# A change to a kernel

A Trainium2 kernel in Tile. Each change is traced through the code before it is run; then its result is given, and at the end why.

## The inputs

From the reference program:

~~~python
D_MODEL = 1024
BATCH = 1
SEQ = 512
DEPTH = 2
MIX_WIDTH = D_MODEL
CONV_A_WIDTH = MIX_WIDTH // 4
DIFF_WIDTH = MIX_WIDTH // 2
CONF_WIDTH = MIX_WIDTH - CONV_A_WIDTH - DIFF_WIDTH
N_DIFF_HEADS = 4
DIFF_HEAD_DIM = DIFF_WIDTH // (2 * N_DIFF_HEADS)
DIFF_V_DIM = 2 * DIFF_HEAD_DIM
SHORT_CONV_K = 3
CONF_CONV_K = 31
ROPE_THETA = 10000.0
Q_BLOCK = 128
FFN_HIDDEN = -(-8 * D_MODEL // (3 * 256)) * 256
RMS_EPS = 1e-6
LN_EPS = 1e-5
IN_SPLITS = [CONV_A_WIDTH, CONV_A_WIDTH, CONV_A_WIDTH,
             DIFF_WIDTH, DIFF_WIDTH, DIFF_WIDTH,
             2 * CONF_WIDTH]
IN_WIDTH = sum(IN_SPLITS)
kernel_name = "hybrid_shortconv_diffattn_conformer"
_drawn_inputs = setup_inputs
def setup_inputs(seed: int = 0) -> dict:
    key = jax.random.key(seed)
    ks = iter(jax.random.split(key, 32))
    f32 = jnp.float32
    def nrm(shape, scale):
        return jax.random.normal(next(ks), shape, f32) * scale
    x = jax.random.normal(next(ks), (BATCH, SEQ, D_MODEL), f32)
    offsets = jax.random.randint(next(ks), (BATCH, 1), 0, 1024, dtype=jnp.int32)
    positions = offsets + jnp.arange(SEQ, dtype=jnp.int32)[None, :]
    return {
        "x": x,
        "positions": positions,
        "mix_norm_g": 1.0 + nrm((DEPTH, D_MODEL), 0.02),
        "w_in": nrm((DEPTH, D_MODEL, IN_WIDTH), D_MODEL ** -0.5),
        "short_conv_w": nrm((DEPTH, SHORT_CONV_K, CONV_A_WIDTH), SHORT_CONV_K ** -0.5),
        "glu_b": nrm((DEPTH, 2 * CONF_WIDTH), 0.02),
        "conf_dw_w": nrm((DEPTH, CONF_CONV_K, CONF_WIDTH), CONF_CONV_K ** -0.5),
        "conf_dw_b": nrm((DEPTH, CONF_WIDTH), 0.02),
        "conf_ln_g": 1.0 + nrm((DEPTH, CONF_WIDTH), 0.02),
        "conf_ln_b": nrm((DEPTH, CONF_WIDTH), 0.02),
        "lam_q1": nrm((DEPTH, DIFF_HEAD_DIM), 0.1),
        "lam_k1": nrm((DEPTH, DIFF_HEAD_DIM), 0.1),
        "lam_q2": nrm((DEPTH, DIFF_HEAD_DIM), 0.1),
        "lam_k2": nrm((DEPTH, DIFF_HEAD_DIM), 0.1),
        "diff_subln_g": 1.0 + nrm((DEPTH, DIFF_V_DIM), 0.02),
        "w_out": nrm((DEPTH, MIX_WIDTH, D_MODEL), MIX_WIDTH ** -0.5),
        "ffn_norm_g": 1.0 + nrm((DEPTH, D_MODEL), 0.02),
        "w_gate": nrm((DEPTH, D_MODEL, FFN_HIDDEN), D_MODEL ** -0.5),
        "w_up": nrm((DEPTH, D_MODEL, FFN_HIDDEN), D_MODEL ** -0.5),
        "w_down": nrm((DEPTH, FFN_HIDDEN, D_MODEL), FFN_HIDDEN ** -0.5),
        "final_norm_g": 1.0 + nrm((D_MODEL,), 0.02),
    }
def setup_inputs(seed=0):
    import zlib
    import numpy as np
    out = dict(_drawn_inputs(seed))
    spreads = {}
    factors = {'glu_b': 5.753,
     'conf_dw_b': 3.065,
     'conf_ln_g': 6.194,
     'conf_ln_b': 6.331,
     'lam_k1': 2.804,
     'diff_subln_g': 4.198,
     'ffn_norm_g': 3.298,
     'final_norm_g': 2.954}
    for name, (base, spread) in spreads.items():
        noise = np.random.default_rng([zlib.crc32(name.encode()), seed]).standard_normal(out[name].shape)
        drawn = base * np.exp(spread * noise) if base else spread * noise
        out[name] = __import__('jax').numpy.asarray(drawn.astype(out[name].dtype))
    for name, factor in factors.items():
        out[name] = (out[name] * factor).astype(out[name].dtype)
    return out
~~~

## The kernel

This version passes the check below.

~~~python
import functools
import math
from contextlib import ExitStack
import numpy as np
import concourse.bass as bass
import concourse.tile as tile
from concourse import mybir
from concourse._compat import with_exitstack
F32 = mybir.dt.float32
F32R = mybir.dt.float32r
I32 = mybir.dt.int32
AF = mybir.ActivationFunctionType
ALU = mybir.AluOpType
AX = mybir.AxisListType
PSUM = bass.MemoryType.PSUM
D = 1024
S = 512
L = 2
P = 128
KC = D // P
FF = 2816
FC = FF // P
FH = FC // 2
HD = 64
K3 = 3
K31 = 31
RMS_EPS = 1e-6
LN_EPS = 1e-5
QS = HD ** -0.5
NEG = -3.0e38
RQ = 0.375 * -0.5
UNITS = 96
KL = 4
FIN_POOL = [[0, 1, 2, 3, 4], [0, 1]]
C_MIXG, C_FFNG, C_SC, C_GLUB, C_DW, C_DWB, C_LNG, C_LNB, C_SUB = 0, 8, 16, 22, 26, 88, 90, 92, 94
C_LAYER = 95
C_FING = L * C_LAYER
C_INV = C_FING + 8
C_MISC = C_INV + 1
NCV = C_MISC + 1
YORDER = [0, 2, 3, 1, 4, 5, 6, 7]
YA, YB, YC = 3, 4, 6
OPEN = 7
DONE = [0, 1, 7, 2, 3, 4, 5, 6]
MAGIC = 12582912.0
TWO_PI = 6.283185307179586
def _parts():
    def cut(v, bits):
        e = math.floor(math.log2(abs(v)))
        q = 2.0 ** (e - bits + 1)
        return math.floor(v / q) * q
    p1 = cut(TWO_PI, 12)
    p2 = cut(TWO_PI - p1, 12)
    p3 = float(np.float32(TWO_PI - p1 - p2))
    return p1, p2, p3
@with_exitstack
def trunk(ctx, tc, xT, pos, wu, cv, lamv, cst, out):
    nc = tc.nc
    V, A, G, T = nc.vector, nc.scalar, nc.gpsimd, nc.tensor
    def pool(name, bufs, **kw):
        return ctx.enter_context(tc.tile_pool(name=name, bufs=bufs, **kw))
    cp = pool("cp", 1)
    pw = pool("pw", 7)
    ph = pool("ph", 8)
    py = pool("py", 4)
    pv = pool("pv", 3)
    pk = pool("pk", 2)
    pt = pool("pt", 6)
    pc = pool("pc", 4)
    pe = pool("pe", 4)
    sm = pool("sm", 4)
    acc = pool("acc", 2, space=PSUM)
    sc = pool("sc", 2, space=PSUM)
    tp = pool("tp", 1, space=PSUM)
    av = pool("av", 1, space=PSUM)
    cvt = cp.tile([P, NCV], F32, name="cvt")
    x = [cp.tile([P, S], F32, name=f"x{k}") for k in range(KC)]
    wraw = {}
    wtiles = {}
    nwt = [0]
    AHEAD = 7 - 1
    lead = [2]
    def load(u):
        if u in wraw or u >= L * UNITS:
            return
        wraw[u] = pw.tile([P, 2, 4 * P], F32, tag="raw", name=f"raw{u}", bufs=3)
        if u:
            eng = G if 4 < u % UNITS < 33 else nc.sync
            eng.dma_start(wraw[u].rearrange("p a b -> p (a b)"), wu[u])
        else:
            for j in range(2):
                nc.sync.dma_start(wraw[u][:, j, :], wu[u, :, 4 * P * j:4 * P * j + 4 * P])
    def prep(i, ahead=True):
        if i >= 2 * L * UNITS or i in wtiles:
            return
        u, half = divmod(i, 2)
        load(u)
        for k in range(1, 2 + half if ahead else 1):
            load(u + k)
        raw = wraw[u][:, half, :]
        t = pw.tile([P, 2, 4 * P], F32R, tag="w", name=f"w{i}")
        wtiles[i] = t
        A.copy(t[:, 0, :], raw)
        if 4 <= u % UNITS < 30 and i % 3:
            A.mul(t[:, 1, :], raw, -1.0)
            G.dma_start(t[:, 1, :], wu[u, :, 4 * P * half:4 * P * half + 4 * P], accum_op=ALU.add)
        else:
            sub = functools.partial(V.tensor_sub, t[:, 1, :], raw, t[:, 0, :].bitcast(F32))
            if ordered[0] and i > 5:
                subs.append(sub)
            else:
                sub()
    subs = []
    ordered = [False]
    def next_half():
        i = nwt[0]
        nwt[0] += 1
        while subs:
            subs.pop(0)()
        for j in range(lead[0] + 1):
            if held and j == lead[0]:
                held.append(i + j)
            else:
                prep(i + j, i + j > 5)
        return wtiles[i]
    held = []
    def release():
        for i in held[1:]:
            prep(i)
        del held[:]
    class Blocks:
        def __init__(self):
            self.n = 4
        def __call__(self):
            if self.n == 4:
                self.t, self.n = next_half(), 0
            c = slice(self.n * P, self.n * P + P)
            self.n += 1
            return self.t[:, 0, c], self.t[:, 1, c]
    block = Blocks()
    def mm3(ps, rh, first, last, w=None):
        hi, lo = w or block()
        T.matmul(ps, lhsT=hi, rhs=rh[:, 0, :], start=first, stop=False)
        T.matmul(ps, lhsT=hi, rhs=rh[:, 1, :], start=False, stop=False)
        T.matmul(ps, lhsT=lo, rhs=rh[:, 0, :], start=False, stop=last)
    def side_by_side(n):
        for k in range(KC - n):
            w = next_half()
            for j in range(4):
                yield k, j, w
        ws = [next_half() for _ in range(n)]
        for j in range(4):
            for k in range(n):
                yield KC - n + k, j, ws[k]
    def four(name):
        ps = [sc.tile([P, 2, S], F32, tag="sc", name=f"{name}{i}") for i in range(2)]
        return [ps[i // 2][:, i % 2, :] for i in range(4)]
    def unit(h, name, ps=None):
        if ps is None:
            ps = acc.tile([P, S], F32, tag="acc", name=name)
        for k in range(KC):
            mm3(ps, h[k], k == 0, k == KC - 1)
        return ps
    consts = {}
    def start():
        nc.sync.dma_start(cvt, cv)
        nc.sync.dma_start(x[0], xT[0])
        load(0)
        nc.sync.dma_start(x[1], xT[1])
        load(1)
        nc.sync.dma_start(x[2], xT[2])
        nc.sync.dma_start(x[3], xT[3])
        load(2)
        nc.sync.dma_start(x[4], xT[4])
        ones_d = cp.tile([P, P], F32, name="ones_d")
        pi = pt.tile([P, P], I32, tag="t", name="posi")
        G.dma_start(pi, pos)
        lv = pt.tile([P, L, 4, HD], F32, tag="t", name="lv")
        G.dma_start(lv, lamv.partition_broadcast(P))
        G.dma_start(ones_d, cst[:, 1, :])
        cs = pt.tile([P, 2, P], F32, tag="t", name="cs")
        G.dma_start(cs, cst[:, 0::2, :])
        warm = sm.tile([P, 1], F32, tag="nm", name="warm")
        V.memset(warm, 0.0)
        A.activation(warm, warm, AF.Sin)
        wz = pt.tile([P, S], mybir.dt.bfloat16, tag="t", name="wz")
        V.memset(wz, 0.0)
        wp = tp.tile([P, S], F32, tag="tp", name="wp")
        for _ in range(10):
            T.matmul(wp, lhsT=wz[:, :P], rhs=wz, start=True, stop=True)
        ones_r = cp.tile([P, P], F32R, name="ones_r")
        idr = cp.tile([P, P], F32R, name="idr")
        maskr = cp.tile([P, P], F32R, name="maskr")
        G.tensor_copy(ones_r, ones_d)
        G.tensor_copy(idr, cs[:, 0, :])
        G.tensor_copy(maskr, cs[:, 1, :])
        consts.update(ones_d=ones_d, ones_r=ones_r, idr=idr, maskr=maskr, ident=idr.bitcast(F32), pi=pi, lv=lv)
    def misc(i):
        return cvt[:, C_MISC + i:C_MISC + i + 1]
    half_pi = misc(0)
    def make_h(k, gcol):
        g = cvt[:, gcol + k:gcol + k + 1]
        h = ph.tile([P, 2, S], F32R, tag="h", name=f"h{k}")
        A.activation(h[:, 0, :], x[k], AF.Copy, scale=g)
        V.scalar_tensor_tensor(h[:, 1, :], x[k], g, h[:, 0, :].bitcast(F32), ALU.mult, ALU.subtract)
        return h
    def add_square(k, run, eng, last=None):
        if run is None:
            run = pt.tile([P, S], F32, tag="t", name="run")
            A.activation(run, x[k], AF.Square)
            return run
        sq = pt.tile([P, S], F32, tag="t", name="sq")
        A.activation(sq, x[k], AF.Square)
        (V if (k == KC - 1 if last is None else last) else eng).tensor_add(run, run, sq)
        return run
    def rsqrt(a, n, key):
        y = sm.tile([P, n], F32, tag=f"rq{key}", name=f"rq{key}", bufs=2)
        t = sm.tile([P, n], F32, tag=f"rt{key}", name=f"rt{key}", bufs=2)
        a2 = sm.tile([P, n], F32, tag=f"ra{key}", name=f"ra{key}", bufs=2)
        V.tensor_scalar(y.bitcast(I32), a.bitcast(I32), -0.5, 1597463007.0, ALU.mult, ALU.add)
        V.tensor_scalar(a2, a, 0.375 ** 2, None, ALU.mult)
        V.tensor_mul(t, a, y)
        V.tensor_mul(t, t, y)
        V.scalar_tensor_tensor(t, t, -10.0 / 3.0, t, ALU.add, ALU.mult)
        V.scalar_tensor_tensor(y, t, 5.0, y, ALU.add, ALU.mult)
        V.tensor_mul(t, a2, y)
        V.tensor_mul(t, t, y)
        V.scalar_tensor_tensor(y, t, -3.0, y, ALU.add, ALU.mult)
        return y
    def scale_of(parts, mul, eps, key, pool, ptag, n=4):
        ps = pool.tile([P, n], F32, tag=ptag, name="ssps")
        for b in range(n):
            for i, t in enumerate(parts):
                T.matmul(ps[:, b:b + 1], lhsT=t[:, b * P:b * P + P], rhs=consts["ones_d"][:, 0:1],
                         start=i == 0, stop=i == len(parts) - 1)
        a = sm.tile([P, n], F32, tag="sca" + key, name="sca", bufs=2)
        V.tensor_scalar(a, ps, mul, eps, ALU.mult, ALU.add)
        y = rsqrt(a, n, key)
        def diag(p, v, dt, tag, eng, **kw):
            dg = p.tile([P, n, P], dt, tag=tag, name="dg", **kw)
            for b in range(n):
                if eng is A:
                    A.activation(dg[:, b, :], consts["ident"], AF.Copy, scale=v[:, b:b + 1])
                else:
                    V.tensor_scalar(dg[:, b, :], consts["ident"], v[:, b:b + 1], None, ALU.mult)
            return dg.rearrange("p a b -> p (a b)")
        V.tensor_scalar(a, y, RQ * D, None, ALU.mult)
        if n < 4:
            dgs = [(diag(pe, a, F32, "at", V, bufs=2), consts["ones_d"])]
        else:
            ah = sm.tile([P, n], F32R, tag="ah" + key, name="ah", bufs=2)
            al = sm.tile([P, n], F32, tag="al" + key, name="al", bufs=2)
            V.tensor_copy(ah, a)
            V.tensor_sub(al, a, ah.bitcast(F32))
            dgs = [(diag(pt, ah.bitcast(F32), F32R, "t", V), consts["ones_r"]), (diag(pt, al, F32R, "t", A), consts["ones_r"])]
        yield y
        pb = pool.tile([P, n * P], F32, tag=ptag, name="rbc")
        for i, (dg, o) in enumerate(dgs):
            T.matmul(pb, lhsT=o, rhs=dg, start=i == 0, stop=i == len(dgs) - 1)
        yield pb
    def make_r(run):
        st = scale_of([run], 1.0, RMS_EPS, "r", tp, "tp")
        y = next(st)
        rT = sm.tile([P, 4], F32, tag="rT", name="rT", bufs=2)
        V.tensor_scalar(rT, y, RQ, None, ALU.mult)
        yield rT
        pb = next(st)
        r = cp.tile([P, S], F32, tag="r", name="r")
        A.copy(r, pb)
        yield r
    def rope_tables():
        p1, p2, p3 = _parts()
        w = pt.tile([P, 3, P], F32, tag="t", name="rt")
        ang, k, kl = (w[:, i, :] for i in range(3))
        kt = pt.tile([P, 3, P], F32R, tag="t", name="kh")
        kh = kt[:, 0, :]
        tab = kt[:, 1:3, :].bitcast(F32)
        cn, sn = tab[:, 0, :], tab[:, 1, :]
        V.tensor_copy(ang, consts["pi"])
        V.tensor_scalar(ang, ang, cvt[:, C_INV:C_INV + 1], None, ALU.mult)
        V.tensor_scalar(k, ang, 1.0 / TWO_PI, MAGIC, ALU.mult, ALU.add)
        V.tensor_scalar(k, k, -MAGIC, None, ALU.add)
        V.tensor_copy(kh, k)
        V.tensor_sub(kl, k, kh.bitcast(F32))
        yield
        for kk, p in ((kh.bitcast(F32), p1), (kl, p1), (kh.bitcast(F32), p2), (kl, p2), (k, p3)):
            V.scalar_tensor_tensor(ang, kk, -p, ang, ALU.mult, ALU.add)
        V.tensor_scalar(ang, ang, 3.1415925, -3.1415925, ALU.min, ALU.max)
        V.scalar_tensor_tensor(kl, ang, -1.0, ang, ALU.mult, ALU.min)
        yield
        A.activation(sn, ang, AF.Sin)
        A.activation(cn, kl, AF.Sin, bias=half_pi)
        dr = tc.dram_tile([32, 2, 4, P], F32, name="tab_dram")
        for b in range(4):
            (G, nc.sync)[b % 2].dma_start(dr[:, :, b, :], tab[32 * b:32 * b + 32, :, :])
        yield dr
    def steps_of(ps, h):
        for k in range(KC):
            mm3(ps, h[k], k == 0, k == KC - 1)
            if k == 2:
                later()
            yield
    pending = []
    def later():
        while pending:
            pending.pop(0)()
    def qk_units(g, kinds, h, cosr, sinr, packs, between):
        for isk in kinds:
            ps = []
            rest = turn_qk(isk, ps, cosr, sinr, packs)
            for i in range(2):
                ps.append(acc.tile([P, S], F32, tag="acc", name="qk"))
                yield from steps_of(ps[i], h)
                between(i)
                next(rest)
    def turn_qk(isk, ps, cosr, sinr, packs):
        t = [pt.tile([P, S], F32, tag="t", name=f"ro{i}") for i in range(4)]
        V.tensor_mul(t[0], ps[0], cosr)
        V.tensor_mul(t[1], ps[0], sinr)
        yield
        V.tensor_mul(t[2], ps[1], sinr)
        V.tensor_mul(t[3], ps[1], cosr)
        V.tensor_sub(t[0], t[0], t[2])
        V.tensor_add(t[1], t[1], t[3])
        if not packs:
            packs += [[pk.tile([P, n, S], F32R, tag=tag, name="p" + tag) for tag, n in (("q", 2), ("k", 4))]
                      for _ in range(2)]
        pending.append(functools.partial(split_and_pack, isk, t, packs))
        yield
    def split_and_pack(isk, t, packs):
        hls = [py.tile([P, 2, S], F32R, tag="yb", name="hl") for _ in range(2)]
        for ab in range(2):
            if isk:
                A.copy(hls[ab][:, 0, :], t[ab])
            else:
                A.mul(hls[ab][:, 0, :], t[ab], QS)
        for ab in range(2):
            o, hl = t[ab], hls[ab]
            if isk:
                V.tensor_sub(hl[:, 1, :], o, hl[:, 0, :].bitcast(F32))
            else:
                V.scalar_tensor_tensor(hl[:, 1, :], o, QS, hl[:, 0, :].bitcast(F32), ALU.mult, ALU.subtract)
        for hh in range(2):
            q, k = packs[hh]
            for ab in range(2):
                hl = hls[ab]
                for m in range(2):
                    src = slice(64 * hh + 32 * m, 64 * hh + 32 * m + 32)
                    for d in range(2):
                        dst = slice(64 * d + 32 * ab, 64 * d + 32 * ab + 32)
                        eng = nc.sync
                        if isk:
                            eng.dma_start(k[dst, 2 * m:2 * m + 2, :].bitcast(F32), hl[src].bitcast(F32))
                        else:
                            eng.dma_start(q[dst, m, :].bitcast(F32), hl[src, d, :].bitcast(F32))
    def values(h, rT, each):
        ws = four("v")
        for n, (k, b, w) in enumerate(side_by_side(1)):
            t = slice(b * P, b * P + P)
            T.matmul(ws[b], lhsT=h[k][:, 0, t], rhs=w[:, 0, :], start=k == 0, stop=False)
            T.matmul(ws[b], lhsT=h[k][:, 0, t], rhs=w[:, 1, :], start=False, stop=False)
            T.matmul(ws[b], lhsT=h[k][:, 1, t], rhs=w[:, 0, :], start=False, stop=k == KC - 1)
            if n == 3:
                later()
            if n % 4 == 3:
                each(n // 4)
        vt = []
        for b in range(4):
            if b % 2 == 0:
                t = pv.tile([P, 2, S], F32, tag="v", name=f"vt{b}")
            A.activation(t[:, b % 2, :], ws[b], AF.Copy, scale=rT[:, b:b + 1])
            vt.append(t[:, b % 2, :])
        return vt
    class Pair:
        def __init__(self, g, packs, vt, nlam, gsub):
            self.g, self.packs, self.vt, self.nlam, self.gsub = g, packs, vt, nlam, gsub
            self.lsum = sm.tile([P, 2, 8], F32, tag="lsum", name="lsum", bufs=2)
            self.ss = sm.tile([P, 8], F32, tag="ss", name="ss", bufs=2)
            self.e, self.at, self.raw = {}, {}, {}
            self.o = None
        def scores(self, b):
            hh, qb = divmod(b, 4)
            q, k = self.packs[hh]
            n = (qb + 1) * P
            qs = slice(qb * P, n)
            ps = sc.tile([P, 2, S], F32, tag="sc", name="ps")
            for m in range(2):
                T.matmul(ps[:, m, :n], lhsT=q[:, m, qs], rhs=k[:, 2 * m, :n], start=True, stop=False)
                T.matmul(ps[:, m, :n], lhsT=q[:, m, qs], rhs=k[:, 2 * m + 1, :n], start=False, stop=False)
                T.matmul(ps[:, m, qs], lhsT=consts["idr"], rhs=consts["maskr"], start=False, stop=True)
            nm = sm.tile([P, 2], F32, tag="nm2", name="nm")
            V.tensor_reduce(nm, ps[:, :, :n], AX.X, ALU.max, negate=True)
            self.e[b] = []
            for m in range(2):
                t = pe.tile([P, S], F32, tag="e", name="e")
                A.activation(t[:, :n], ps[:, m, :n], AF.Exp, bias=nm[:, m:m + 1], accum_out=self.lsum[:, m, b:b + 1])
                self.e[b].append(t)
        def weigh(self, b):
            n = (b % 4 + 1) * P
            e = self.e[b]
            c = sm.tile([P, 1], F32, tag="c", name="c")
            V.reciprocal(c, self.lsum[:, 1, b:b + 1])
            V.tensor_scalar(c, c, self.lsum[:, 0, b:b + 1], self.nlam, ALU.mult, ALU.mult)
            V.scalar_tensor_tensor(e[0][:, :n], e[1][:, :n], c, e[0][:, :n], ALU.mult, ALU.add)
        def turn(self, b):
            n = (b % 4 + 1) * P
            e = self.e.pop(b)[0]
            pT = tp.tile([P, S], F32, tag="tp", name="pT")
            for kb in range(b % 4 + 1):
                ks = slice(kb * P, kb * P + P)
                T.transpose(pT[:, ks], e[:, ks], consts["ident"])
            at = pe.tile([P, S], F32, tag="at", name="at", bufs=2)
            A.copy(at[:, :n], pT[:, :n])
            self.at[b] = at
        def values(self, b):
            hh, qb = divmod(b, 4)
            if qb == 0:
                self.o = av.tile([P, 4, P], F32, tag="av", name="o")
                self.raw[hh] = pe.tile([P, 4, P], F32, tag="os", name="os", bufs=3)
            o = self.o[:, qb, :]
            at = self.at.pop(b)
            es = slice((2 * self.g + hh) * P, (2 * self.g + hh) * P + P)
            for kb in range(qb + 1):
                ks = slice(kb * P, kb * P + P)
                T.matmul(o, lhsT=at[:, ks], rhs=self.vt[kb][:, es], start=kb == 0, stop=kb == qb)
            junk = sm.tile([P, P], mybir.dt.bfloat16, tag="junk", name="junk", bufs=1)
            A.activation(junk, o, AF.Square, accum_out=self.ss[:, b:b + 1])
            A.copy(self.raw[hh][:, qb, :], o)
        def norm(self):
            e1 = sm.tile([P, 8], F32, tag="e1", name="e1", bufs=2)
            l1 = self.lsum[:, 0, :]
            V.scalar_tensor_tensor(e1, l1, RMS_EPS, l1, ALU.mult, ALU.mult)
            V.scalar_tensor_tensor(e1, self.ss, 1.0 / P, e1, ALU.mult, ALU.add)
            y0 = rsqrt(e1, 8, "h")
            for b in range(8):
                o = self.raw[b // 4][:, b % 4, :]
                A.activation(o, o, AF.Copy, scale=y0[:, b:b + 1])
        def finish(self, hh):
            pT = tp.tile([P, S], F32, tag="tp", name="oT")
            for qb in range(4):
                T.transpose(pT[:, qb * P:qb * P + P], self.raw[hh][:, qb, :], consts["ident"])
            y = py.tile([P, 2, S], F32R, tag="yb", name="yb")
            A.activation(y[:, 0, :], pT, AF.Copy, scale=self.gsub)
            V.scalar_tensor_tensor(y[:, 1, :], pT, self.gsub, y[:, 0, :].bitcast(F32), ALU.mult, ALU.subtract)
            return y
    def conf_gate(pp, r, cb):
        ts = []
        for i in range(2):
            t = pt.tile([P, S], F32, tag="t", name="tc1")
            t2 = pt.tile([P, S], F32, tag="t", name="tc2")
            V.tensor_mul(t2, pp[2 * i + 1], r)
            V.tensor_mul(t, pp[2 * i], r)
            A.activation(t2, t2, AF.Sigmoid, bias=cvt[:, cb + C_GLUB + 2 + i:cb + C_GLUB + 3 + i])
            ts.append((t, t2))
        pads = []
        for i, (t, t2) in enumerate(ts):
            pad = pc.tile([P, S], F32, tag="pad", name="pad")
            V.scalar_tensor_tensor(pad, t, cvt[:, cb + C_GLUB + i:cb + C_GLUB + i + 1], t2, ALU.add, ALU.mult)
            pads.append(pad)
        return pads
    def conf_taps(pads, accs, cb):
        for i in range(2):
            pad = pads[i]
            c = cb + C_DW + 31 * i + K31 - 1
            a = pc.tile([P, S], F32, tag="pad", name="acc")
            accs.append(a)
            V.tensor_scalar(a, pad, cvt[:, c:c + 1], cvt[:, cb + C_DWB + i:cb + C_DWB + i + 1], ALU.mult, ALU.add)
            yield
            for d in range(1, K31):
                V.scalar_tensor_tensor(a[:, d:], pad[:, :S - d], cvt[:, c - d:c - d + 1], a[:, d:], ALU.mult, ALU.add)
                yield
    def conf_out(accs, cb):
        s = pt.tile([P, S], F32, tag="t", name="lns")
        V.tensor_add(s, accs[0], accs[1])
        yield
        mu = tp.tile([P, S], F32, tag="tp", name="mu")
        T.matmul(mu, lhsT=consts["ones_d"], rhs=s, start=True, stop=True)
        sq = []
        for i in range(2):
            V.scalar_tensor_tensor(accs[i], mu, -4.0, accs[i], ALU.mult, ALU.add)
            t = pt.tile([P, S], F32, tag="t", name="lnsq")
            A.activation(t, accs[i], AF.Square)
            sq.append(t)
        V.tensor_add(sq[0], sq[0], sq[1])
        yield
        st = scale_of([sq[0]], 4.0, LN_EPS, "ln", tp, "tp")
        next(st)
        yield
        rb = next(st)
        ys = []
        for i in range(2):
            y = py.tile([P, 2, S], F32R, tag="ya", name="yc")
            ys.append(y)
            V.tensor_mul(accs[i], accs[i], rb)
            A.activation(accs[i], accs[i], AF.Silu, scale=cvt[:, cb + C_LNG + i:cb + C_LNG + i + 1],
                         bias=cvt[:, cb + C_LNB + i:cb + C_LNB + i + 1])
            A.copy(y[:, 0, :], accs[i])
            V.tensor_sub(y[:, 1, :], accs[i], y[:, 0, :].bitcast(F32))
        yield ys
    def short_units(i, h, r, r2, cb, y):
        def wt(d):
            c = cb + C_SC + 3 * i + K3 - 1 - d
            return cvt[:, c:c + 1]
        def new(name):
            return acc.tile([P, S], F32, tag="acc", name=name)
        ps = new("ax")
        yield from steps_of(ps, h)
        t = pt.tile([P, S], F32, tag="t", name="tx")
        V.tensor_mul(t, ps, r2)
        ps = new("ac")
        yield from steps_of(ps, h)
        V.tensor_mul(t, ps, t)
        a = pt.tile([P, S], F32, tag="t", name="sacc")
        A.activation(a, t, AF.Copy, scale=wt(0))
        def rest():
            for d in range(1, K3):
                V.scalar_tensor_tensor(a[:, d:], t[:, :S - d], wt(d), a[:, d:], ALU.mult, ALU.add)
            V.tensor_mul(a, a, r)
        pending.append(rest)
        ps = new("ab")
        yield from steps_of(ps, h)
        V.tensor_mul(a, ps, a)
        ya = py.tile([P, 2, S], F32R, tag="ya", name="ya")
        A.copy(ya[:, 0, :], a)
        V.tensor_sub(ya[:, 1, :], a, ya[:, 0, :].bitcast(F32))
        y[i] = ya
    def mixing(l, h, run, each):
        ordered[0] = True
        cb = l * C_LAYER
        y = [None] * 8
        pq = [acc.tile([P, S], F32, tag="acc", name="qk") for _ in range(2)]
        pp = four("cc")
        def six(k):
            for ps in pq + pp:
                mm3(ps, h[k], k == 0, k == KC - 1)
        if l == 0:
            start()
            hs = []
            def chunk(k):
                h.append(make_h(k, C_MIXG))
                if k:
                    hs.append(add_square(k - 1, hs[-1] if hs else None, V, True))
            rt = rope_tables()
            next(rt), next(rt)
            prep(0, False)
            chunk(0)
            prep(1, False)
            chunk(1)
            tab = next(rt)
            state["tab"] = tab
            lam = lambdas()
            for k in range(6):
                lead[0] = (1, 2, 2, 3, 3, 3)[k]
                six(k)
                if k < 3:
                    nc.sync.dma_start(x[k + 5], xT[k + 5])
                chunk(k + 2)
                if k == 1:
                    next(lam)
            hs.append(add_square(KC - 1, hs[-1], V, True))
            run = hs[-1]
            lead[0] = AHEAD - 1
        else:
            for k in range(6):
                six(k)
        tab = state["tab"]
        mr = make_r(run)
        rT = next(mr)
        cosr = pt.tile([P, S], F32, tag="cosr", name="cosr", bufs=1)
        sinr = pt.tile([P, S], F32, tag="sinr", name="sinr", bufs=1)
        for i, t in enumerate((cosr, sinr)):
            for q in range(4):
                (G, nc.sync)[i].dma_start(t[32 * q:32 * q + 32, :], tab[:, i].rearrange("j b t -> j (b t)"))
        six(6)
        lead[0] = AHEAD
        r = next(mr)
        for t in (cosr, sinr):
            V.tensor_mul(t, t, r)
        six(7)
        packs = [[], []]
        rest = turn_qk(False, pq, cosr, sinr, packs[0])
        next(rest), next(rest)
        pads = conf_gate(pp, r, cb)
        later()
        accs = []
        taps = conf_taps(pads, accs, cb)
        def tap(n):
            for _ in range(n):
                next(taps, None)
        for _ in qk_units(0, (True,), h, cosr, sinr, packs[0], lambda n: tap((2, 4)[n])):
            pass
        if l == 0:
            state["lam"] = next(lam)
        else:
            ex = sm.tile([P, 1], F32, tag="nm", name="ex")
            A.activation(ex, cvt[:, 0:1], AF.Exp, scale=0.0)
        nlam, gsub = (v[l] for v in state["lam"])
        vt = values(h, rT, lambda n: tap(3))
        def fills():
            yield from qk_units(1, (False, True), h, cosr, sinr, packs[1], lambda n: None)
            r2 = pt.tile([P, S], F32, tag="cosr", name="r2", bufs=1)
            V.tensor_mul(r2, r, r)
            later()
            for i in range(2):
                yield from short_units(i, h, r, r2, cb, y)
            two = []
            for dc in range(OPEN):
                if dc < 2:
                    od.append(acc.tile([P, S], F32, tag="acc", name=f"od{dc}"))
                elif dc < 6:
                    if dc % 2 == 0:
                        two.append(sc.tile([P, 2, S], F32, tag="sc", name=f"od{dc}"))
                    od.append(two[-1][:, dc % 2, :])
                else:
                    od.append(av.tile([P, S], F32, tag="av", name="od6"))
                yield from grow(dc, 0, YA)
        od = []
        def grow(dc, a, b):
            for k in range(a, b):
                mm3(od[dc], y[YORDER[k]], k == 0, k == KC - 1)
                yield
        def grown(*a):
            for _ in grow(*a):
                pass
        filler = fills()
        def fill(n):
            for _ in range(n):
                next(filler, None)
        pairs = [Pair(0, packs[0], vt, nlam, gsub)]
        def slot(now, taps, also=None):
            blocks.append(now)
            before, first = blocks[-2], blocks[-3]
            if now:
                now[0].scores(now[1])
            held.append(None)
            fill(2)
            if first:
                first[0].values(first[1])
            if before:
                before[0].turn(before[1])
            release()
            tap(taps)
            if now:
                now[0].weigh(now[1])
            fill(2)
            if also:
                also()
        blocks = [None, None]
        fill(4)
        for b in range(8):
            slot((pairs[0], b), 1)
        pairs.append(Pair(1, packs[1], vt, nlam, gsub))
        def head(hh):
            def run():
                y[2 + hh] = pairs[hh // 2].finish(hh % 2)
            return run
        for also in (None, pairs[0].norm, None, head(0)):
            slot(None, 2, also)
        for b in range(8):
            slot((pairs[1], b), (0, 2, 2, 2, 2, 2, 0, 2)[b], None if b else head(1))
        slot(None, K31 * 2)
        ln = conf_out(accs, cb)
        slot(None, 0, lambda: next(ln))
        pairs[1].norm()
        fill(2)
        next(ln)
        fill(5)
        next(ln)
        fill(K31)
        y[4] = pairs[1].finish(0)
        for dc in range(OPEN):
            grown(dc, YA, YB)
            if dc == 2:
                y[5] = pairs[1].finish(1)
        y[6], y[7] = next(ln)
        for dc in range(OPEN):
            grown(dc, YB, YC)
        for dc in DONE:
            if dc < OPEN:
                grown(dc, YC, KC)
            else:
                od.append(acc.tile([P, S], F32, tag="acc", name="od7"))
                grown(dc, 0, KC)
            each(dc, od[dc])
        ordered[0] = False
        while subs:
            subs.pop(0)()
    def stream(ins, each):
        n = len(ins)
        for dc in range(KC):
            ps = acc.tile([P, S], F32, tag="acc", name="od")
            for k in range(n):
                mm3(ps, ins[k], k == 0, k == n - 1)
            each(dc, ps)
    def last_down(acts):
        NA = KC - 6
        H = S // 2
        run = pt.tile([P, S], F32, tag="t", name="run")
        for dc in range(KC):
            n = FH if dc < NA else FH - KL
            ps = acc.tile([P, S], F32, tag="acc", name="od")
            for k in range(n):
                mm3(ps, acts[k], k == 0, k == n - 1)
            V.tensor_add(x[dc], x[dc], ps)
            if dc == 0:
                A.activation(run, x[dc], AF.Square)
            elif dc < NA:
                sq = pt.tile([P, S], F32, tag="t", name="sq")
                A.activation(sq, x[dc], AF.Square)
                G.tensor_add(run, run, sq)
        last = [[block() for _ in range(KL)] for _ in range(6)]
        outs = [ph.tile([P, 2, S], F32, tag="h", name=f"fo{i}") for i in range(KC // 2)]
        g = [cvt[:, C_FING + k:C_FING + k + 1] for k in range(KC)]
        rb = []
        for i in range(2):
            cs = slice(i * H, i * H + H)
            for j in range(6):
                p, tag = ((acc, "acc"), (sc, "sc"))[j % 2]
                q = p.tile([P, H], F32, tag=tag, name="ol")
                for k in range(KL):
                    hi, lo = last[j][k]
                    rh = acts[FH - KL + k]
                    T.matmul(q, lhsT=hi, rhs=rh[:, 0, cs], start=k == 0, stop=False)
                    T.matmul(q, lhsT=hi, rhs=rh[:, 1, cs], start=False, stop=False)
                    T.matmul(q, lhsT=lo, rhs=rh[:, 0, cs], start=False, stop=k == KL - 1)
                t = x[NA + j][:, cs]
                V.tensor_add(t, t, q)
                sq = pe.tile([P, H], F32, tag="e", name="sqh")
                A.activation(sq, t, AF.Square)
                if j < 5:
                    V.tensor_add(run[:, cs], run[:, cs], sq)
            st = scale_of([run[:, cs], sq], 1.0, RMS_EPS, f"f{i}", tp, "tp", n=2)
            next(st)
            rb.append(next(st))
        for i in range(2):
            cs = slice(i * H, i * H + H)
            r = pt.tile([P, H], F32, tag="t", name="rf")
            A.copy(r, rb[i])
            for k in range(KC):
                o = outs[k // 2][:, k % 2, cs]
                A.activation(o, x[k][:, cs], AF.Copy, scale=g[k])
                if k in FIN_POOL[i]:
                    G.tensor_mul(o, o, r)
                else:
                    V.tensor_mul(o, o, rb[i])
                if k % 2:
                    nc.sync.dma_start(out[k - 1:k + 1, :, cs].rearrange("k p t -> p k t"), outs[k // 2][:, :, cs])
    def lambdas():
        lv = consts["lv"]
        lp = pt.tile([P, L, 2, HD], F32, tag="t", name="lp")
        V.tensor_mul(lp, lv[:, :, 0:2, :], lv[:, :, 2:4, :])
        la = sm.tile([P, L, 2], F32, tag="la", name="la", bufs=1)
        V.tensor_reduce(la, lp, AX.X, ALU.add)
        yield
        A.activation(la, la, AF.Exp)
        nlams, gsubs = [], []
        for l in range(L):
            lam_init = 0.8 - 0.6 * math.exp(-0.3 * l)
            nlam = sm.tile([P, 1], F32, tag=f"nlam{l}", name="nlam", bufs=1)
            V.tensor_sub(nlam, la[:, l, 0:1], la[:, l, 1:2])
            V.tensor_scalar(nlam, nlam, lam_init, -1.0, ALU.add, ALU.mult)
            gsub = sm.tile([P, 1], F32, tag=f"gsub{l}", name="gsub", bufs=1)
            c = l * C_LAYER + C_SUB
            V.tensor_scalar(gsub, cvt[:, c:c + 1], (1.0 - lam_init) * RQ, None, ALU.mult)
            nlams.append(nlam)
            gsubs.append(gsub)
        yield nlams, gsubs
    run = None
    h = []
    state = {}
    for l in range(L):
        cb = l * C_LAYER
        st = {"run": None, "h": [None] * KC}
        def after_mix(dc, ps):
            V.tensor_add(x[dc], x[dc], ps)
            st["h"][dc] = make_h(dc, cb + C_FFNG)
            st["run"] = add_square(dc, st["run"], G, dc == DONE[-1])
        with tc.manual_schedule():
            mixing(l, h, run, after_mix)
        h = [st["h"][dc] for dc in DONE]
        r = None
        run2 = st["run"]
        st = {"run": None, "h": []}
        def add_only(dc, ps):
            V.tensor_add(x[dc], x[dc], ps)
        def half_two(dc, ps):
            V.tensor_add(x[dc], x[dc], ps)
            if l + 1 < L:
                st["h"].append(make_h(dc, cb + C_LAYER + C_MIXG))
            st["run"] = add_square(dc, st["run"], G)
        for half in range(2):
            acts = []
            for f in range(FH):
                if r is None:
                    mr = make_r(run2)
                    next(mr)
                    r = next(mr)
                gp = unit(h, "gp")
                if f % 2 == 0:
                    ups = sc.tile([P, 2, S], F32, tag="sc", name="up")
                up = unit(h, "up", ups[:, f % 2, :])
                t = pt.tile([P, S], F32, tag="t", name="tg")
                V.tensor_mul(t, gp, r)
                A.activation(t, t, AF.Silu)
                G.tensor_mul(t, t, r)
                a = (py if f < 8 else pv).tile([P, 2, S], F32R, tag=("yb", "ya", "v")[f // 4], name="act")
                V.tensor_mul(t, up, t)
                A.copy(a[:, 0, :], t)
                V.tensor_sub(a[:, 1, :], t, a[:, 0, :].bitcast(F32))
                acts.append(a)
            if half and l == L - 1:
                last_down(acts)
            else:
                stream(acts, half_two if half else add_only)
        h = st["h"]
        run = st["run"]
def _units(w_in, w_out, w_gate, w_up, w_down):
    res = []
    for l in range(L):
        wi = w_in[l].reshape(KC, P, -1)
        u = []
        def cols(idx):
            u.append(wi[:, :, idx].transpose(1, 0, 2).reshape(P, KC * P))
        def rng(o):
            return np.arange(o, o + P)
        def qk(base, g, ab):
            hh, m, j = np.meshgrid(np.arange(2), np.arange(2), np.arange(32), indexing="ij")
            return (base + m * 256 + (2 * g + hh) * 64 + ab * 32 + j).ravel()
        def pair(base, g):
            for ab in range(2):
                cols(qk(base, g, ab))
        six = [qk(768, 0, 0), qk(768, 0, 1), rng(2304), rng(2560), rng(2304 + P), rng(2560 + P)]
        b = np.stack([wi[:, :, i] for i in six], axis=1).reshape(-1, 8, P, P)
        u.extend(b.transpose(0, 2, 1, 3).reshape(-1, P, 8 * P))
        pair(1280, 0)
        for i in range(4):
            u.append(wi[2 * i:2 * i + 2, :, 1792:2304].transpose(1, 0, 2).reshape(P, 2 * S))
        pair(768, 1)
        pair(1280, 1)
        for i in range(2):
            cols(rng(512 + P * i))
            cols(rng(256 + P * i))
            cols(rng(P * i))
        def blocks(w, ks):
            b = w.reshape(-1, P, KC, P)[ks]
            b = b.transpose(2, 0, 1, 3).reshape(-1, 8, P, P)
            u.extend(b.transpose(0, 2, 1, 3).reshape(-1, P, 8 * P))
        b = w_out[l].reshape(KC, P, KC, P)[YORDER].transpose(2, 0, 1, 3)
        b = np.concatenate([v.reshape(-1, P, P) for v in
                            [b[:OPEN, :YA], b[:OPEN, YA:YB], b[:OPEN, YB:YC]] + [b[dc, YC if dc < OPEN else 0:] for dc in DONE]])
        u.extend(b.reshape(-1, 8, P, P).transpose(0, 2, 1, 3).reshape(-1, P, 8 * P))
        wg = w_gate[l].reshape(KC, P, FF)[DONE]
        wp = w_up[l].reshape(KC, P, FF)[DONE]
        for half in range(2):
            for f in range(half * FH, half * FH + FH):
                for w in (wg, wp):
                    u.append(w[:, :, f * P:f * P + P].transpose(1, 0, 2).reshape(P, KC * P))
            ks = list(range(half * FH, half * FH + FH))
            if half and l == L - 1:
                b = w_down[l].reshape(FC, P, KC, P)[ks].transpose(2, 0, 1, 3)
                b = np.concatenate([v.reshape(-1, P, P) for v in (b[:KC - 6], b[KC - 6:, :FH - KL], b[KC - 6:, FH - KL:])])
                u.extend(b.reshape(-1, 8, P, P).transpose(0, 2, 1, 3).reshape(-1, P, 8 * P))
            else:
                blocks(w_down[l], ks)
        res.extend(u)
    assert len(res) == L * UNITS
    return np.ascontiguousarray(np.stack(res))
def kernel(x, positions, mix_norm_g, w_in, short_conv_w, glu_b, conf_dw_w, conf_dw_b,
           conf_ln_g, conf_ln_b, lam_q1, lam_k1, lam_q2, lam_k2, diff_subln_g, w_out,
           ffn_norm_g, w_gate, w_up, w_down, final_norm_g):
    import concourse.bacc as bacc
    from concourse.bass_utils import run_bass_kernel_spmd
    f = np.float32
    def a(v):
        return np.asarray(v)
    def col(v):
        return a(v).reshape(-1, P).T
    cvs = []
    for l in range(L):
        cvs += [col(mix_norm_g[l]), col(ffn_norm_g[l])]
        cvs += [a(short_conv_w[l])[:, i * P:i * P + P].T for i in range(2)]
        cvs += [col(glu_b[l])]
        cvs += [a(conf_dw_w[l])[:, i * P:i * P + P].T for i in range(2)]
        cvs += [col(conf_dw_b[l]), col(conf_ln_g[l]), col(conf_ln_b[l]), col(diff_subln_g[l])]
    cvs += [col(final_norm_g)]
    inv = f(1.0) / (10000.0 ** (np.arange(0, HD, 2) / HD)).astype(f)
    cvs += [np.tile(inv, 4).reshape(P, 1)]
    cvs += [np.full((P, 1), v, f) for v in (math.pi / 2,)]
    cvs = np.ascontiguousarray(np.concatenate(cvs, axis=1))
    assert cvs.shape == (P, NCV), cvs.shape
    tri = np.where(np.arange(P)[None, :] <= np.arange(P)[:, None], 0.0, NEG)
    cst = np.stack([np.eye(P), np.full((P, P), 1.0 / D), tri], axis=1).astype(f)
    arrays = {
        "xT": np.ascontiguousarray(a(x).reshape(S, D).T.reshape(KC, P, S)),
        "pos": np.ascontiguousarray(np.repeat(a(positions).reshape(4, 1, P), 32, axis=1).reshape(P, P)),
        "wu": _units(a(w_in), a(w_out), a(w_gate), a(w_up), a(w_down)),
        "cv": cvs,
        "lamv": np.ascontiguousarray(np.stack([a(lam_q1), a(lam_q2), a(lam_k1), a(lam_k2)], axis=1)),
        "cst": cst,
    }
    nc = bacc.Bacc("TRN2", target_bir_lowering=False, num_devices=1)
    args = [nc.dram_tensor(n, v.shape, mybir.dt.from_np(v.dtype), kind="ExternalInput").ap()
            for n, v in arrays.items()]
    args.append(nc.dram_tensor("yT", (KC, P, S), F32, kind="ExternalOutput").ap())
    with tile.TileContext(nc, schedule_with_timeline_sim=True) as tc:
        trunk(tc, *args)
    r = run_bass_kernel_spmd(nc, [arrays], core_ids=[0])
    return np.ascontiguousarray(np.asarray(r.results[0]["yT"]).reshape(D, S).T).reshape(1, S, D)
~~~

## The check

Each version is built for the chip and then run in the instruction-level simulator with its race detector on. The run must end, and the outputs must be finite and agree with the reference within bounds. A version can fail by a data race, a semaphore race, a deadlock, NaN or inf, wrong values, a read of memory that it has not written, or a refusal by the build. The simulator fills memory that was never written with NaN and refuses most reads of bytes that still belong to an earlier tile. Tile gives a tile its slot at its first write; tiles of one tag take their slots in the order in which the code first writes them, while other ready work may be reordered; a deadlock over slots is found when the kernel is built.

## Change 1, to the kernel above

~~~diff
--- before.py
+++ after.py
@@ -60,12 +60,13 @@
     def pool(name, bufs, **kw):
         return ctx.enter_context(tc.tile_pool(name=name, bufs=bufs, **kw))
     cp = pool("cp", 1)
-    pw = pool("pw", 7)
+    pw = pool("pw", 6)
     ph = pool("ph", 8)
     py = pool("py", 4)
     pv = pool("pv", 3)
     pk = pool("pk", 2)
-    pt = pool("pt", 6)
+    pr = pool("pr", 2)
+    pt = pool("pt", 5)
     pc = pool("pc", 4)
     pe = pool("pe", 4)
     sm = pool("sm", 4)
@@ -78,7 +79,7 @@
     wraw = {}
     wtiles = {}
     nwt = [0]
-    AHEAD = 7 - 1
+    AHEAD = 6 - 1
     lead = [2]
     def load(u):
         if u in wraw or u >= L * UNITS:
@@ -155,9 +156,8 @@
     def four(name):
         ps = [sc.tile([P, 2, S], F32, tag="sc", name=f"{name}{i}") for i in range(2)]
         return [ps[i // 2][:, i % 2, :] for i in range(4)]
-    def unit(h, name, ps=None):
-        if ps is None:
-            ps = acc.tile([P, S], F32, tag="acc", name=name)
+    def unit(h, name, pool=None):
+        ps = (pool or acc).tile([P, S], F32, tag="sc" if pool else "acc", name=name)
         for k in range(KC):
             mm3(ps, h[k], k == 0, k == KC - 1)
         return ps
@@ -304,12 +304,13 @@
     def later():
         while pending:
             pending.pop(0)()
-    def qk_units(g, kinds, h, cosr, sinr, packs, between):
+    def qk_units(g, kinds, h, cosr, sinr, packs, between, first=False):
         for isk in kinds:
             ps = []
             rest = turn_qk(isk, ps, cosr, sinr, packs)
             for i in range(2):
-                ps.append(acc.tile([P, S], F32, tag="acc", name="qk"))
+                p, tag = (av, "av") if first and not i else (acc, "acc")
+                ps.append(p.tile([P, S], F32, tag=tag, name="qk"))
                 yield from steps_of(ps[i], h)
                 between(i)
                 next(rest)
@@ -328,7 +329,7 @@
         pending.append(functools.partial(split_and_pack, isk, t, packs))
         yield
     def split_and_pack(isk, t, packs):
-        hls = [py.tile([P, 2, S], F32R, tag="yb", name="hl") for _ in range(2)]
+        hls = [pr.tile([P, 2, S], F32R, tag="hl", name="hl") for _ in range(2)]
         for ab in range(2):
             if isk:
                 A.copy(hls[ab][:, 0, :], t[ab])
@@ -528,11 +529,15 @@
         ordered[0] = True
         cb = l * C_LAYER
         y = [None] * 8
-        pq = [acc.tile([P, S], F32, tag="acc", name="qk") for _ in range(2)]
+        packs = [[], []]
+        pq = [acc.tile([P, S], F32, tag="acc", name="qk") for _ in range(2)] if l == 0 else []
         pp = four("cc")
-        def six(k):
-            for ps in pq + pp:
-                mm3(ps, h[k], k == 0, k == KC - 1)
+        def chunks(ks):
+            for k in ks:
+                w = next_half() if l else None
+                for j, ps in enumerate(pq + pp):
+                    c = slice(j * P, j * P + P)
+                    mm3(ps, h[k], k == 0, k == KC - 1, w and (w[:, 0, c], w[:, 1, c]))
         if l == 0:
             start()
             hs = []
@@ -546,12 +551,11 @@
             chunk(0)
             prep(1, False)
             chunk(1)
-            tab = next(rt)
-            state["tab"] = tab
+            state["tab"] = next(rt)
             lam = lambdas()
             for k in range(6):
                 lead[0] = (1, 2, 2, 3, 3, 3)[k]
-                six(k)
+                chunks([k])
                 if k < 3:
                     nc.sync.dma_start(x[k + 5], xT[k + 5])
                 chunk(k + 2)
@@ -561,8 +565,7 @@
             run = hs[-1]
             lead[0] = AHEAD - 1
         else:
-            for k in range(6):
-                six(k)
+            chunks(range(6))
         tab = state["tab"]
         mr = make_r(run)
         rT = next(mr)
@@ -571,23 +574,28 @@
         for i, t in enumerate((cosr, sinr)):
             for q in range(4):
                 (G, nc.sync)[i].dma_start(t[32 * q:32 * q + 32, :], tab[:, i].rearrange("j b t -> j (b t)"))
-        six(6)
+        chunks([6] if l == 0 else [6, 7])
         lead[0] = AHEAD
         r = next(mr)
-        for t in (cosr, sinr):
-            V.tensor_mul(t, t, r)
-        six(7)
-        packs = [[], []]
-        rest = turn_qk(False, pq, cosr, sinr, packs[0])
-        next(rest), next(rest)
+        if l == 0:
+            for t in (cosr, sinr):
+                V.tensor_mul(t, t, r)
+            chunks([7])
+            rest = turn_qk(False, pq, cosr, sinr, packs[0])
+            next(rest), next(rest)
+            later()
         pads = conf_gate(pp, r, cb)
-        later()
         accs = []
         taps = conf_taps(pads, accs, cb)
         def tap(n):
             for _ in range(n):
                 next(taps, None)
-        for _ in qk_units(0, (True,), h, cosr, sinr, packs[0], lambda n: tap((2, 4)[n])):
+        if l:
+            for t in (cosr, sinr):
+                V.tensor_mul(t, t, r)
+            for _ in qk_units(0, (False,), h, cosr, sinr, packs[0], lambda n: None):
+                pass
+        for _ in qk_units(0, (True,), h, cosr, sinr, packs[0], lambda n: tap((1, 4)[n]), l == 0):
             pass
         if l == 0:
             state["lam"] = next(lam)
@@ -603,16 +611,8 @@
             later()
             for i in range(2):
                 yield from short_units(i, h, r, r2, cb, y)
-            two = []
-            for dc in range(OPEN):
-                if dc < 2:
-                    od.append(acc.tile([P, S], F32, tag="acc", name=f"od{dc}"))
-                elif dc < 6:
-                    if dc % 2 == 0:
-                        two.append(sc.tile([P, 2, S], F32, tag="sc", name=f"od{dc}"))
-                    od.append(two[-1][:, dc % 2, :])
-                else:
-                    od.append(av.tile([P, S], F32, tag="av", name="od6"))
+            for dc in range(2):
+                od.append(acc.tile([P, S], F32, tag="acc", name=f"od{dc}"))
                 yield from grow(dc, 0, YA)
         od = []
         def grow(dc, a, b):
@@ -646,7 +646,6 @@
             if also:
                 also()
         blocks = [None, None]
-        fill(4)
         for b in range(8):
             slot((pairs[0], b), 1)
         pairs.append(Pair(1, packs[1], vt, nlam, gsub))
@@ -662,11 +661,13 @@
         ln = conf_out(accs, cb)
         slot(None, 0, lambda: next(ln))
         pairs[1].norm()
-        fill(2)
-        next(ln)
-        fill(5)
-        next(ln)
-        fill(K31)
+        two = [sc.tile([P, 2, S], F32, tag="sc", name=f"od{i}") for i in range(2)]
+        od += [two[i // 2][:, i % 2, :] for i in range(4)]
+        od.append(av.tile([P, S], F32, tag="av", name="od6"))
+        for dc in range(2, OPEN):
+            grown(dc, 0, YA)
+            if dc in (2, 4):
+                next(ln)
         y[4] = pairs[1].finish(0)
         for dc in range(OPEN):
             grown(dc, YA, YB)
@@ -795,10 +796,7 @@
                     mr = make_r(run2)
                     next(mr)
                     r = next(mr)
-                gp = unit(h, "gp")
-                if f % 2 == 0:
-                    ups = sc.tile([P, 2, S], F32, tag="sc", name="up")
-                up = unit(h, "up", ups[:, f % 2, :])
+                gp, up = unit(h, "gp"), unit(h, "up", sc)
                 t = pt.tile([P, S], F32, tag="t", name="tg")
                 V.tensor_mul(t, gp, r)
                 A.activation(t, t, AF.Silu)
@@ -829,9 +827,15 @@
         def pair(base, g):
             for ab in range(2):
                 cols(qk(base, g, ab))
-        six = [qk(768, 0, 0), qk(768, 0, 1), rng(2304), rng(2560), rng(2304 + P), rng(2560 + P)]
-        b = np.stack([wi[:, :, i] for i in six], axis=1).reshape(-1, 8, P, P)
-        u.extend(b.transpose(0, 2, 1, 3).reshape(-1, P, 8 * P))
+        cidx = np.concatenate([rng(2304), rng(2560), rng(2304 + P), rng(2560 + P)])
+        if l == 0:
+            cidx = np.concatenate([qk(768, 0, 0), qk(768, 0, 1), cidx])
+            b = wi[:, :, cidx].reshape(KC, P, 6, P).transpose(0, 2, 1, 3).reshape(-1, 8, P, P)
+            u.extend(b.transpose(0, 2, 1, 3).reshape(-1, P, 8 * P))
+        else:
+            for i in range(4):
+                u.append(wi[2 * i:2 * i + 2][:, :, cidx].transpose(1, 0, 2).reshape(P, 2 * S))
+            pair(768, 0)
         pair(1280, 0)
         for i in range(4):
             u.append(wi[2 * i:2 * i + 2, :, 1792:2304].transpose(1, 0, 2).reshape(P, 2 * S))
~~~

### Trace

1. Hunks in order.
   - Pools: tag `w` goes from 7 to 6 slots, tag `t` from 6 to 5, and a new pool `pr` has tag `hl` with 2 slots of [P,2,S].
   - `AHEAD` becomes 5.
   - `unit` takes a pool, so `up` is its own tile on tag `sc`.
   - `qk_units` may place its first PSUM tile on `av`.
   - `split_and_pack` stages in `hl` instead of `yb`.
   - `six` becomes `chunks`. In layer 1 it covers only the four `cc` outputs, read from whole weight halves, and q runs afterwards through `qk_units`.
   - In layer 0, `later()` moves before `conf_gate`.
   - The filler keeps only od0 and od1, `fill(4)` goes, and od2 to od6 are made after the slots.
   - `_units` gets a layer-1 order.

2. Does SBUF still fit? Bytes per partition:
   - cp: cvt 800, x 16384, ones_d, ones_r, idr and maskr 2048, r 2048, giving 21280.
   - pw: raw 3·4096 plus w 6·4096, giving 36864. ph 32768. py 32768. pv 12288. pk 8192+16384 = 24576. pr 8192.
   - pt: 5·2048 plus cosr and sinr 4096, giving 14336. pc 8192. pe 8192+4096+6144 = 18432.
   - sm, at 32 B granularity: rq/rt/ra 960, sca 256, ah/al 256, rT 64, nm/nm2/c 384, lsum 128, ss 64, junk 256, e1 64, la 32, nlam/gsub 128, giving 2592.
   - The total is 212288. The Trainium skill's SBUF page gives about 208 KiB usable, 212992. About 700 bytes remain. The 32-byte padding is an assumption, so this fits but is tight.

3. PSUM: acc 2 banks, sc 2×2, tp 1, av 1, eight in all. A [P,S] tile on `sc` occupies an existing slot. Bank count unchanged.

4. Do the weights arrive in the order read? Layer 0: `cidx` has 768 columns; `reshape(KC, P, 6, P).transpose(0, 2, 1, 3)` gives 48 blocks, k-major, as before. Layer 1: each of four units is [P, 2·512], so half j holds k=2i+j with columns 2304, 2560, 2432, 2688. `chunks` reads `w[:, 0, c]` for j=0..3 against `pp`, the same column order. Then `pair(768, 0)` matches q, and `pair(1280, 0)` matches k. 4+2 units replace 6, so 96 per layer stands, and every block run before a direct `next_half` is a multiple of 4. Order holds.

5. Can six `w` slots starve? `next_half` at lead 5 prepares i to i+5, six tiles; i+5 takes the slot of i−1, whose matmuls come earlier in code. The sharpest place is `last`, which holds 24 blocks, six halves. Before it, 2·11+6·7 = 64 blocks end on a half boundary. The held halves are 378 to 383; 383 takes 377's slot, already consumed, and `prep` returns at 384. It fits exactly.

6. Five `t` slots at startup: pi, lv, cs, wz and w fill five. kt needs one back: `V.tensor_copy(ang, consts["pi"])` already read pi. Then lv, kt, run, sq and lp make at most five once w has been read by the Sin calls.
   Layer 0 after that: `turn_qk` uses four, and t[0], t[1] live until the split. `conf_gate` needs four more; 2+4 would exceed five, but `later()` now stands before it, which frees them first.
   Layer 1: `conf_gate` finishes before q is turned. Each later q split runs at k==2 of the next unit, before the next turn writes. `values` calls `later()` at n==3.

7. Two `hl` slots: can a split wait on itself? Each split writes two; the next split waits for the DMAs of the last. The g=1 q split falls in filler call 19, slot b=4 (calls 17 to 20). Its DMAs into q[hh=1] need the slot that pair 0 reads until `scores(7)`, so the sync queue stalls until slot 7. Weight loads there have `4 < u % UNITS < 33` and go through G, so PE is not starved. The g=1 k split is call 33, slot 8, after `scores(7)` on PE; ACT's write to `hl` therefore waits on something already issued. The chain runs forward only.

8. Is the filler exhausted without `fill(4)`? Yields: qk 4·8 = 32, short 2·3·8 = 48, grow 2·3 = 6, total 86. Slots: 8+4+8+1+1 = 22, with 4 fills each, 88. od0 and od1 are therefore finished before od2. packs[1] is complete at call 33, and pair 1 first scores after 48 calls.
   `grow` starts at call 81 in slot 21; it reads y[0], set at call 57, y[2], set in slot 12, and y[3], set in slot 13. All are set.

9. New od places: `od` is 0, 1, then four halves of two `sc` tiles, then av, so indices 2 to 6 agree. The last `sc` reads are the Exp of scores(7), and the last av reads are in `values(7)` of slot 22. Both precede. Each accumulation owns its bank, so `first_mm` clearing a whole bank, as the Trainium skill's PSUM page describes, touches no other group.

10. `conf_out`: first `next(ln)` in slot 22, after `slot(None, K31 * 2)` ran all 62 taps. The second and third come after dc 2 and 4, and the fourth yields `ys`. tp takes mu, ssps, oT, oT, rbc in turn, each read before the next. `t` holds sq[0] and two diagonals, under five.

11. First k unit on `av` in layer 0: V reads both products before pair 0 writes `o`, which is tracked as another tile of that tag. In layer 1 q and k share the two `acc` slots; `turn_qk` frees them through earlier V reads. `cosr` and `sinr` are multiplied by r before either use in both branches, once per layer. r2 overwrites `cosr` only after the last turn of g=1.

12. FFN: one `up` per `sc` slot, read by `V.tensor_mul(t, up, t)`; two slots suffice. Acts still use yb, ya and v as 4+4+3. `w and (...)` and `pool or acc` rely on ordinary object truth; nothing printed contradicts it.

13. Weighing: no order, value or slot fault was followed to a failure. The riskiest new access is the `hl` write by ACT behind DMAs that wait for `scores(7)`, closed by call 33 lying in slot 8. The other risk is the SBUF margin of about 700 bytes. The forecast is a pass.

Verdict before the run: it passes the check (chance of passing: 85 in 100).

### Result

The version passed the check.

## Why change 1 passed

A near version deadlocked:

~~~text
DeadlockException: Deadlock detected!
Tile tc1_522 (needed by I-525, InstTensorTensor from kernel.py::452) is waiting for a slot of tag 't' of pool 'pt' (bufs=5); all of that tag's slots are held by ro0_503, ro1_504, tc1_517, tc2_518, tc2_523.
Tile raw11_597 (needed by I-598, InstDMACopy from kernel.py::90) is waiting for a slot of tag 'raw' of pool 'pw' (bufs=3); all of that tag's slots are held by raw10_555, raw7_366, raw9_483.
Tile w21_654 (needed by I-655, InstTensorCopy from kernel.py::104) is waiting for a slot of tag 'w' of pool 'pw' (bufs=6); all of that tag's slots are held by w15_485, w16_487, w17_557, w18_573, w19_599, w20_615.
[cut]
~~~

From that version to this one:

~~~diff
--- before.py
+++ after.py
@@ -305,10 +305,11 @@
         while pending:
             pending.pop(0)()
-    def qk_units(g, kinds, h, cosr, sinr, packs, between):
+    def qk_units(g, kinds, h, cosr, sinr, packs, between, first=False):
         for isk in kinds:
             ps = []
             rest = turn_qk(isk, ps, cosr, sinr, packs)
             for i in range(2):
-                ps.append(acc.tile([P, S], F32, tag="acc", name="qk"))
+                p, tag = (av, "av") if first and not i else (acc, "acc")
+                ps.append(p.tile([P, S], F32, tag=tag, name="qk"))
                 yield from steps_of(ps[i], h)
                 between(i)
@@ -583,6 +584,6 @@
             rest = turn_qk(False, pq, cosr, sinr, packs[0])
             next(rest), next(rest)
+            later()
         pads = conf_gate(pp, r, cb)
-        later()
         accs = []
         taps = conf_taps(pads, accs, cb)
@@ -595,5 +596,5 @@
             for _ in qk_units(0, (False,), h, cosr, sinr, packs[0], lambda n: None):
                 pass
-        for _ in qk_units(0, (True,), h, cosr, sinr, packs[0], lambda n: tap((1, 4)[n])):
+        for _ in qk_units(0, (True,), h, cosr, sinr, packs[0], lambda n: tap((1, 4)[n]), l == 0):
             pass
         if l == 0:
~~~

In layer 0 `turn_qk` leaves `t[0]` and `t[1]` live on tag `t`, because the queued `split_and_pack` still has to read them. `conf_gate` then writes four more tiles, `tc1` and `tc2` twice, and reads each for the last time only after all four are written. That needs 2+4 = 6 slots, and `pt = pool("pt", 5)` gives 5. The kernel before the change had `later()` after `conf_gate` too, but its 6 slots just sufficed.

The line that keeps this version right is `later()` before `pads = conf_gate(pp, r, cb)`. The reads that free `ro0` and `ro1` now come first in code, so `conf_gate` needs 4 of 5.

The near version kept `later()` below. Its message names exactly this state: `tc1_522` waits while `ro0_503`, `ro1_504`, `tc1_517`, `tc2_518` and `tc2_523` hold the five slots. The waits for `raw11_597` and `w21_654` are likely downstream of the stalled queues. The deciding rule, that a tile waits until a slot of its tag is released, comes from the message. The `av` placement of the first k tile does not touch tag `t`; a version without it but with the moved call is not shown.

On a chip. No chip run of this version is shown, and a pass in the simulator leaves that open.

The trace in hindsight. Step 6 decided it: "2+4 would exceed five, but `later()` now stands before it" is the mechanism the near version's message shows.

One false detail: step 10 says `slot(None, K31 * 2)` "ran all 62 taps". Earlier calls already ran 5+24+8+8+12 = 57, so that slot runs the last 5; its conclusion, that the taps are complete before `conf_out`, stands. Step 7 numbers the slots from 0, steps 8 to 10 from 1, so call 33 in slot 8 and call 81 in slot 21 are on different bases. The other counts recompute: 212288 bytes, 86 yields against 88 fills, calls 19 and 33, halves 378 to 383.

The pass settles the SBUF margin, which step 2 based on an assumed 32-byte padding, and the `hl` doubt of step 7, as far as build and simulator go.

To carry over. When a tag loses a slot, add the tiles that a deferred callback still has to read to those the next function writes before its first release, and check that the callback runs before that function if the sum exceeds the slots.
